# A change to a kernel

A Trainium2 kernel in Tile. Each change is traced through the code before it is run; then its result is given, and at the end why.

## The inputs

From the reference program:

~~~python
D_MODEL = 2048
BATCH = 1
SEQ = 512
DEPTH = 2
N_MIXERS = 2
N_ATTN_LAYERS = (DEPTH + 1) // 2
N_RWKV_LAYERS = DEPTH // 2
N_VRES_LAYERS = max(N_RWKV_LAYERS - 1, 0)
DA_HEAD_DIM = 128
DA_VALUE_DIM = 2 * DA_HEAD_DIM
DA_HEADS = D_MODEL // DA_VALUE_DIM
DA_WIDTH = DA_HEADS * DA_VALUE_DIM
DA_IN_COLS = 4 * DA_WIDTH
ROPE_THETA = 10000.0
Q_BLOCK = 128
RW_HEAD_DIM = 64
RW_HEADS = D_MODEL // RW_HEAD_DIM
RW_WIDTH = RW_HEADS * RW_HEAD_DIM
DECAY_RANK = max(32, int(round(1.8 * D_MODEL ** 0.5 / 32)) * 32)
ICLR_RANK = max(32, int(round(1.8 * D_MODEL ** 0.5 / 32)) * 32)
VRES_RANK = max(32, int(round(1.3 * D_MODEL ** 0.5 / 32)) * 32)
RW_IN_COLS = 4 * RW_WIDTH + DECAY_RANK + ICLR_RANK
RW_SPLITS = [RW_WIDTH, 2 * RW_WIDTH, 3 * RW_WIDTH, 4 * RW_WIDTH, 4 * RW_WIDTH + DECAY_RANK]
GN_EPS = 64e-5
NORM_EPS = 1e-6
kernel_name = "hybrid_diffattn_rwkv7_interleaved"
F32 = jnp.float32
~~~

The reference program's inputs, by name, type and shape:

~~~text
x: float32 [1, 512, 2048]
positions: int32 [1, 512]
norm_w: float32 [2, 2048]
da_w_in: float32 [1, 2048, 8192]
da_q_gain: float32 [1, 128]
da_k_gain: float32 [1, 128]
da_lam_q1: float32 [1, 128]
da_lam_k1: float32 [1, 128]
da_lam_q2: float32 [1, 128]
da_lam_k2: float32 [1, 128]
da_subln_w: float32 [1, 256]
da_w_out: float32 [1, 2048, 2048]
rw_w_in: float32 [1, 2048, 8384]
rw_mu: float32 [1, 8384]
rw_w0: float32 [1, 2048]
rw_decay_up: float32 [1, 96, 2048]
rw_a0: float32 [1, 2048]
rw_iclr_up: float32 [1, 96, 2048]
rw_k_k: float32 [1, 2048]
rw_k_a: float32 [1, 2048]
rw_r_k: float32 [1, 32, 64]
rw_gn_w: float32 [1, 2048]
rw_gn_b: float32 [1, 2048]
rw_w_out: float32 [1, 2048, 2048]
rw_vres_down: float32 [0, 2048, 64]
rw_vres_mu: float32 [0, 64]
rw_v0: float32 [0, 2048]
rw_vres_up: float32 [0, 64, 2048]
~~~

## The kernel

This version passes the check below. Parts that the changes do not touch are left out, as marked.

~~~python
import math
from contextlib import ExitStack
import numpy as np
import concourse.bacc as _bacc
import concourse.bass as bass
import concourse.tile as tile
from concourse import mybir
from concourse._compat import with_exitstack
from concourse.bass_utils import run_bass_kernel_spmd
from concourse.masks import make_identity
F32 = mybir.dt.float32
F32R = mybir.dt.float32r
# ... lines 13 to 19 left out
P = 128
# ... lines 21 to 23 left out
NT = T // P
NH = 8
# ... lines 26 to 45 left out
    y = sh[:].bitcast(F32)
    for i in range(3):
        nc.vector.tensor_mul(t[:], y, y)
        nc.vector.scalar_tensor_tensor(t[:], t[:], -0.5, v, ALU.mult, ALU.mult)
        o = out if i == 2 else y
        nc.vector.scalar_tensor_tensor(o, t[:], 1.5, y, ALU.add, ALU.mult)
def load_w(g, raw, block, k0, ks, queue=None):
    with g.tc.issue_after(g.last) if g.last and not queue else ExitStack():
        ld = (queue or g.nc.sync).dma_start(out=raw[:, ks, :], in_=block[:, k0 + ks.start : k0 + ks.stop, :])
    g.last = ld.ins if g.last and not queue else g.last
    return ld.ins
class Halves:
    def __init__(self, parts, n):
        self.parts, self.n = parts, n
    def __getitem__(self, at):
        return self.parts[at[1] // self.n][at[0], at[1] % self.n, at[2]]
@urgent
def split_w(g, block, kg, cols, k0, raw=None):
    nc = g.nc
    held = raw is not None and block is not None
    if raw is None:
        raw = g.wraw.tile([P, kg, cols], F32, name="wraw", tag="wraw")
        load_w(g, raw, block, k0, slice(0, kg))
    n = kg // 2
    his, los = [], []
    for k in range(0, kg, n):
        hi = g.wh.tile([P, n, cols], F32R, name="wh", tag="wh")
        lo = g.wl.tile([P, n, cols], F32R, name="wl", tag="wl")
        with ExitStack() as after:
            if held and k0 + k < 4:
                for ins in g.made[k0 + k - 1] if k0 + k else [g.made_prm]:
                    after.enter_context(g.tc.issue_after(ins))
            nc.scalar.copy(hi[:], raw[:, k : k + n])
            g.split = nc.vector.tensor_sub(lo[:], raw[:, k : k + n], hi[:].bitcast(F32)).ins
        his.append(hi)
        los.append(lo)
    return Halves(his, n), Halves(los, n)
def mm3(nc, out, aH, aL, bH, bL, start, stop, g=None, skip=False):
    for a, b, s, e in ((aH, bH, start, False), (aH, bL, False, False), (aL, bH, False, stop)):
        m = nc.tensor.matmul(out, a, b, start=s, stop=e, skip_group_check=skip)
        if g:
# ... lines 87 to 94 stand in the diff
            self.wait = next(self.steps, None)
        if g.state and g.later:
            with g.tc.issue_after(g.state.ins):
                g.later.pop(0)()
        g.state = None
        if self.wait is None:
            g.chains.remove(self)
    def finish(self, g):
        while self.wait is not None:
            with g.tc.issue_after(g.m.ins):
                self.step(g)
class Solve:
    def __init__(self, g, steps):
        self.steps = steps
        g.solve = self
        self.step(g)
    def step(self, g, m=None):
        g.at = m
        with g.tc.high_priority(offset=SOLVE):
            self.wait = next(self.steps, None)
        if self.wait is None:
            g.solve = None
    def finish(self, g):
        while self.wait is not None:
# ... lines 119 to 124 stand in the diff
            g.solve.step(g, m)
# ... lines 126 to 132 stand in the diff
    nc = g.nc
    pts = [g.pp.tile([P, 512], F32, name="pp", tag="pp") if t < npp else
           g.ps.tile([P, 512], F32, name="pt", tag="pb", bufs=2) for t in range(NT)]
    KG = 1024 // cols
    m = None
    for k0 in range(0, KT, KG):
        raw, fine = g.first.pop(0) if g.first else (None, False)
        if fine:
            more(1, None)
        wh, wl = split_w(g, block, KG, cols, k0, raw)
        slow = more and late and k0 + KG == KT
        by_k = fine or slow or 0 < k0 < KT - KG
        order = [(k, t) for k in range(KG) for t in range(NT)] if by_k else \
                [(k, t) for t in range(NT) for k in range(KG)]
        for i, (k, t) in enumerate(order):
            if more and (fine and i % 2 == 0 or i in (0, 2, 4)):
                more(1 + i // 2 if fine else k0 + (k + 1 + i % 4 // 2 if slow else KG + i // 2), m)
            kk = k0 + k
            s = slice(t * P, (t + 1) * P)
            m = mm3(nc, pts[t][:, :cols], aH[kk][:, s], aL[kk][:, s], wh[:, k, :], wl[:, k, :],
                    kk == 0, kk == KT - 1, g)
    return pts
def fetch_rows(g, pieces, queue, tag="junk", bufs=2):
    t = g.tmpc.tile([P, P], F32, name="prow", tag=tag, bufs=bufs)
    for r0, n, ap in pieces:
        queue.dma_start(out=t[r0 : r0 + n, :], in_=ap)
    return t
def load_rows(g, pieces, rows, queue=None, t=None, o=None):
    nc = g.nc
    t = t or fetch_rows(g, pieces, queue)
    ps = g.ps.tile([P, 512], F32, name="prp", tag="pa", bufs=2)
    nc.tensor.transpose(ps[:, :rows], t[:rows, :], g.ident[:rows, :rows])
    o = o or g.const.tile([P, rows], F32, name=f"prm{pieces[0][2].tensor.name}")
    g.made_prm = nc.vector.tensor_copy(o[:], ps[:, :rows]).ins
    return o
def rope_tables(g, aps):
    nc = g.nc
    c, tmp = g.lc, g.tmpc
    pos_i = tmp.tile([P, NT], I32, name="pos_i")
    nc.sync.dma_start(out=pos_i[:], in_=aps["positions"].rearrange("o (t p) -> (o p) t", p=P),)
    pos = tmp.tile([P, NT], F32, name="pos")
# ... lines 174 to 180 left out
    MAGIC = 12582912.0
    nc.vector.tensor_scalar(n[:], ang[:], 1.0 / (2 * math.pi), MAGIC, ALU.mult, ALU.add)
    nc.vector.tensor_scalar(n[:], n[:], MAGIC, None, ALU.subtract)
    rest = 2 * math.pi
    for bits in (4, 12, 20, None):
        part = rest if bits is None else math.floor(rest * 2 ** (bits - 2)) / 2 ** (bits - 2)
        rest -= part
        nc.vector.scalar_tensor_tensor(ang[:], n[:], -part, ang[:], ALU.mult, ALU.add)
    nc.vector.tensor_scalar(ang[:], ang[:], math.pi, -math.pi, ALU.min, ALU.max)
    sn = tmp.tile([P, NT, 64], F32, name="sn")
    cs = tmp.tile([P, NT, 64], F32, name="cs")
    nc.scalar.activation(sn[:], ang[:], AF.Sin)
    nc.scalar.activation(cs[:], ang[:], AF.Sin, scale=0.5)
    nc.vector.tensor_mul(cs[:], cs[:], cs[:])
    nc.vector.tensor_scalar(cs[:], cs[:], -2.0, 1.0, ALU.mult, ALU.add)
    g.C = c.tile([P, NT, 2, P], F32, name="ropeC")
    g.S = c.tile([P, NT, 2, P], F32, name="ropeS")
    for i, nm in enumerate(("da_q_gain", "da_k_gain")):
        gn = tmp.tile([P, P], F32, name="gain" + nm)
        nc.sync.dma_start(out=gn[:], in_=aps[nm][0].partition_broadcast(P))
        for t in range(NT):
            nc.vector.tensor_mul(g.C[:, t, i, 0:64], cs[:, t, :], gn[:, 0:64])
            nc.vector.tensor_mul(g.C[:, t, i, 64:128], cs[:, t, :], gn[:, 64:128])
            nc.vector.scalar_tensor_tensor(g.S[:, t, i, 0:64], sn[:, t, :], -1.0, gn[:, 64:128],
                                           ALU.mult, ALU.mult)
            nc.vector.tensor_mul(g.S[:, t, i, 64:128], sn[:, t, :], gn[:, 0:64])
def lambda_full(g, aps):
    nc = g.nc
    e = []
    for i in (1, 2):
        a = g.tmpc.tile([P, P], F32, name=f"lq{i}")
        b = g.tmpc.tile([P, P], F32, name=f"lk{i}")
        nc.sync.dma_start(out=a[:], in_=aps[f"da_lam_q{i}"][0].partition_broadcast(P))
        nc.sync.dma_start(out=b[:], in_=aps[f"da_lam_k{i}"][0].partition_broadcast(P))
        nc.vector.tensor_mul(a[:], a[:], b[:])
        s = g.tmpc.tile([P, 1], F32, name=f"ls{i}")
        nc.vector.reduce_sum(s[:], a[:], AX.X)
        nc.scalar.activation(s[:], s[:], AF.Exp)
        e.append(s)
    g.neglam = g.const.tile([P, 1], F32, name="neglam")
# ... lines 221 to 228 stand in the diff
def rope(g, q, t):
    nc, t1 = g.nc, q.t1s[t]
    t2 = g.work.tile([P, 512], F32, name="t2", tag="p1", bufs=1)
    for c in range(4):
        cs = slice(c * P, (c + 1) * P)
        nc.scalar.activation(t2[:, cs], t1[:, cs], AF.Square, scale=g.rstd0[:, t : t + 1],
                             accum_out=q.ss[:, t, c : c + 1])
    t1v = t1[:].rearrange("p (a b c) -> p a b c", a=2, b=2)
    t2v = t2[:].rearrange("p (a b c) -> p a b c", a=2, b=2)
    def tab(x, lo, hi):
        return x[:, t, :, None, lo:hi].to_broadcast([P, 2, 2, hi - lo])
    nc.vector.tensor_mul(t2v[:, :, :, 0:64], t1v[:, :, :, 64:128], tab(g.S, 0, 64))
    nc.vector.tensor_mul(t2v[:, :, :, 64:128], t1v[:, :, :, 0:64], tab(g.S, 64, 128))
    nc.vector.tensor_mul(t1v, t1v, tab(g.C, 0, P))
    nc.vector.tensor_add(t1[:], t1[:], t2[:])
def norm_qk(g, q):
    nc, ss, rr = g.nc, q.ss, q.rr
    nc.vector.tensor_scalar(ss[:], ss[:], 1.0 / P, EPS, ALU.mult, ALU.add)
    rsqrt(g, rr[:].rearrange("p t c -> p (t c)"), ss[:].rearrange("p t c -> p (t c)"), 4 * NT, "r16")
    nc.vector.tensor_mul(rr[:], rr[:], g.rstd0[:, :, None].to_broadcast([P, NT, 4]))
    nc.vector.tensor_scalar(q.sq[:], rr[:, :, 0:2], P ** -0.5, None, ALU.mult)
    for t in range(NT):
        for c in (2, 3):
            cs = slice(c * P, (c + 1) * P)
            nc.scalar.activation(q.t1s[t][:, cs], q.t1s[t][:, cs], AF.Copy, scale=rr[:, t, c : c + 1])
def head_qk(g, qk):
    q = QK(g)
    for t in range(NT):
        with g.tc.high_priority(offset=AHEAD):
            g.nc.scalar.copy(q.t1s[t][:], qk[t][:])
    for t in range(NT):
        rope(g, q, t)
    norm_qk(g, q)
    return q
def head_qkT(g):
    w = g.work
    return (w.tile([P, 4, T], F32R, name="qkT", tag="qkT", bufs=1),
            w.tile([P, 4, T], F32R, name="qkL", tag="qkL", bufs=1))
def keys(g, q, qkT, gap):
    for t in range(NT):
        turn_qk(g, q.t1s, *qkT, t)
        yield gap
def turn_qk(g, t1s, qkT, qkL, t):
    nc = g.nc
    pt = g.ps.tile([P, 512], F32, name="pt", tag="pb")
    for c in range(4):
        nc.tensor.transpose(pt[:, c * P : (c + 1) * P], t1s[t][:, c * P : (c + 1) * P], g.ident[:])
    ts = slice(t * P, (t + 1) * P)
    pv = pt[:].rearrange("p (c q) -> p c q", c=4)
    nc.scalar.copy(qkT[:, :, ts], pv)
    nc.vector.tensor_sub(qkL[:, :, ts], pv, qkT[:, :, ts].bitcast(F32))
class VG:
    def __init__(self, g):
        self.V = g.work.tile([P, NT, 256], F32R, name="V", tag="V", bufs=1)
        self.VL = g.work.tile([P, NT, 256], F32R, name="VL", tag="VL", bufs=1)
        self.G = g.work.tile([P, NT, 256], F32, name="G", tag="G", bufs=1)
    def convert(self, g, t, vg):
        nc, w, V, VL, G = g.nc, g.work, self.V, self.VL, self.G
# ... lines 287 to 292 left out
def attention(g, h, qkT, qkL, sq, vg, gap, rows=None, yT=None):
    nc, w = g.nc, g.work
    V, VL, G = vg.V, vg.VL, vg.G
    blocks = [Ctx() for _ in range(NT)]
    def scores(t):
# ... lines 298 to 302 left out
        for c in range(2):
            s = g.ps.tile([P, 512], F32, name="sc", tag="pa", bufs=2)
            ts = slice(t * P, (t + 1) * P)
            mm3(nc, s[:, :N], qkT[:, c, ts], qkL[:, c, ts], qkT[:, 2 + c, 0:N], qkL[:, 2 + c, 0:N], True, True)
# ... lines 307 to 321 left out
    def turn(t):
# ... lines 323 to 326 left out
        b.at = w.tile([P, 512], F32R, name="at", tag="at", bufs=1)
        b.al = w.tile([P, 512], F32R, name="al", tag="al", bufs=1)
        nc.scalar.copy(b.at[:, :N], pt[:, :N])
        nc.vector.tensor_sub(b.al[:, :N], pt[:, :N], b.at[:, :N].bitcast(F32))
    def weigh(t):
        b = blocks[t]
        o = g.ps.tile([P, 512], F32, name="o", tag="pc")
        for i in range(t + 1):
            bs = slice(i * P, (i + 1) * P)
            mm3(nc, o[:, :256], b.at[:, bs], b.al[:, bs], V[:, i, :], VL[:, i, :], i == 0, i == t)
# ... lines 337 to 343 left out
    def turn_y(t):
# ... lines 345 to 348 left out
        to = yT[:, :, ts] if yT is not None else w.tile([P, 2, P], F32, name="yT", tag="yT", bufs=1)
        for c in range(2):
            nc.scalar.activation(to[:, c, :], pt[:, c * P : (c + 1) * P], AF.Copy, scale=g.subw[:, c : c + 1])
        if yT is None:
# ... lines 353 to 366 left out
    if yT is not None:
# ... lines 368 to 378 left out
class Feed:
    def __init__(self, g, src, n, home):
        self.g, self.src, self.n, self.home, self.raw, self.rows = g, src, n, home, [], []
        self.load(6)
        self.split(4)
# ... lines 384 to 393 left out
class Tokens:
    def __init__(self, parts):
        self.parts = parts
    def __getitem__(self, at):
        return self.parts[at[1]][at[0], at[2]]
class Rows:
    def __init__(self, pairs, i):
        self.pairs, self.i = pairs, i
    def __getitem__(self, k):
        return self.pairs[k][self.i]
KP = 8
# ... lines 405 to 407 left out
class Seven:
    def __init__(self, g, aps):
        self.g, self.made = g, 0
        self.win = aps["da_w_in"]
        tags = [t for t in LOW for _ in range(LOW[t])]
        n = len(GROUPS)
        self.S = {nm: [g.low.tile([P, 2, 2, 256], F32R, name=nm, tag=t, bufs=LOW[t]) for t in tags[n * i : n * i + n]]
                  for i, nm in enumerate(("S1", "S2", "S4"))}
        self.T = g.work.tile([P, KP, 512], F32, name="T", tag="T", bufs=1)
    def banks(self):
        g = self.g
        self.B, self.A = [[g.pp.tile([P, 512], F32, name="pp", tag="pp") for _ in range(2)] for _ in range(2)]
        self.U, self.W = [[g.const.tile([P, 512], F32, name="u", tag=f"dd{i}{x}") for x in "HL"] for i in range(2)]
    def forms(self, n, _):
# ... lines 422 to 429 left out
    def form_sums(self, i):
# ... lines 431 to 433 left out
        tops, lows = [g.work.tile([P, 2, 512], F32, name="form", tag=("V", "VL", "G", "qkL")[(2 * i + x) % 3], bufs=1)
                      for x in range(2)]
        for o, kb in ((tops, k0), (lows, KP + k0)):
# ... lines 437 to 459 left out
    @property
    def ahead(self):
        return self.g.tc.high_priority(offset=AHEAD)
    def raw(self, n, k0, half, h):
        with self.ahead:
            raw = self.g.wraw.tile([P, n, 512], F32, name="wraw", tag="wraw")[:]
        self.fetch(raw, k0, half, h)
        return [raw]
    def prime(self, h):
        for k, n in GROUPS:
            self.fetch(self.T[:, k : k + n], KP + k, QH, h)
    def split(self, raws):
        g, out = self.g, []
        with self.ahead:
            for raw in raws:
                for k in range(raw.shape[1]):
                    hi = g.wh.tile([P, 512], F32R, name="wh", tag="wh")
                    lo = g.wl.tile([P, 512], F32R, name="wl", tag="wl")
                    g.nc.scalar.copy(hi[:], raw[:, k])
                    g.nc.vector.tensor_sub(lo[:], raw[:, k], hi[:].bitcast(F32))
                    out.append((hi, lo))
        return out
    def rows(self, k0, half):
        return lambda k, t: [x[k0 + k][:, half * 256 + t * P : half * 256 + t * P + P] for x in (self.g.hH, self.g.hL)]
    def form(self, nm):
        return lambda k, t: [self.S[nm][k // 2][:, k % 2, i, t * P : t * P + P] for i in range(2)]
    def product(self, out, lhs, raw, then=None, first=True, end=True):
        for k, n in GROUPS:
            raws = raw(k, n)
            for i, w in enumerate(self.split(raws)):
                for t in range(2):
                    mm3(self.g.nc, out[t][:], *lhs(k + i, t), w[0][:], w[1][:], first and k + i == 0,
                        end and k + i == KP - 1, self.g, True)
            if then:
                then(k, n, raws)
    def copy(self, out, ps):
        with self.g.tc.high_priority(offset=SCAN):
            for o, x in zip(out, ps):
                self.g.nc.scalar.copy(o[:], x[:])
    def take(self, out, x, y, op=ALU.add):
# ... lines 500 to 517 stand in the diff
            def then(k, n, raws):
                self.fetch(T[:, k : k + n], k0 + k, half, h, True)
            return then
        def renew(k, n, raws):
# ... lines 522 to 532 stand in the diff
            for i, x in enumerate(raws):
                self.fetch(x, k + i, QH, h, True)
        P1 = self.rows(0, 1), tile_of, grow(0, VH)
        P2 = self.rows(0, 0), keep, widen
        P3 = self.rows(KP, 0), lambda k, n: self.raw(n, KP + k, VH, h)
        P4 = self.form("S2"), tile_of, grow(KP, VH)
        P5 = self.rows(KP, 1), tile_of, renew
        P6 = self.form("S1"), lambda k, n: held[k // 2]
        P7 = self.form("S4"), tile_of, grow(0, QH)
        sub = ALU.subtract
# ... lines 543 to 549 stand in the diff
            self.copy(U, B)
            self.product(B, *P7)
# ... lines 552 to 557 stand in the diff
            self.take(W, W, A)
            self.product(A, *P6)
            self.take(q01, q01, B, sub)
            self.take(W, W, B)
            self.product(B, *P5)
            qkT = scores()
            late = (W, B)
# ... lines 565 to 570 stand in the diff
            self.product(A, *P4, first=False)
            self.copy(W, B)
            self.product(B, *P6)
            self.take(q01, q01, A, sub)
            self.take(W, W, A)
            self.product(A, *P5)
            qkT = scores()
# ... lines 578 to 584 stand in the diff
        with g.tc.high_priority(offset=AHEAD if h == NH - 1 else 0):
            for t, x in ((2, W[0]), (3, W[1]), (0, U[0]), (1, U[1])):
                vg.convert(g, t, x)
        self.A, self.B = B, A
        return qkT + (q.sq, vg)
NS = 6
KG = 2
PLACES = {"11": (0, 0), "12": (0, 1), "21": (1, 0), "22": (1, 1)}
def sum_forms(g, src, i, rows, homes):
    nc = g.nc
    for r, k0 in zip(rows, (i * KG, NS + i * KG)):
        nc.gpsimd.dma_start(out=r, in_=src[k0 * P : (k0 + KG) * P, :].rearrange("(k p) t -> p k t", p=P))
    (a, b), (c, d) = [(r[:, :, 0:256], r[:, :, 256:512]) for r in rows]
    out = {}
    for nm, o, x, y, op in (("S1", d, b, d, ALU.subtract), ("S3", b, a, b, ALU.subtract),
                            ("S2", d, d, a, ALU.subtract), ("S4", c, c, d, ALU.add)):
        with g.tc.issue_after(g.rowsplit):
            nc.vector.tensor_tensor(out=o, in0=x, in1=y, op=op)
        tags = homes[i][nm]
        n = KG if len(tags) < 2 * KG else 1
        if len(tags) == 1:
            pool, t, m = tags[0]
            both = pool.tile([P, 2, n, 256], F32R, name="f" + nm, tag=t, bufs=m)
            at = [both[:, 0], both[:, 1]]
        else:
            at = [x[0].tile([P, n, 256], F32R, name="f" + nm, tag=x[1], bufs=x[2])[:] if type(x) is tuple else x
                  for x in tags]
        out[nm] = []
        for x in range(KG // n):
            hi, lo, v = at[2 * x], at[2 * x + 1], o[:, x * n : (x + 1) * n]
            nc.scalar.copy(hi, v)
            nc.vector.tensor_sub(lo, v, hi.bitcast(F32))
            out[nm] += [(hi[:, k], lo[:, k]) for k in range(n)]
    return out
def add_w(g, raw, w, k0, c):
    g.nc.gpsimd.dma_start(out=raw, in_=w[c // 512, :, k0 : k0 + KG, :], accum_op=ALU.add)
def seven(g, w, load, rows, sums, c1, c2, acc, Ts, banks, done, begin=None):
    nc = g.nc
    def products(out, lhs, wt, first, end):
        for k in range(KG):
            for t in range(2):
                aH, aL = lhs(k, t)
                mm3(nc, out[t][:], aH, aL, wt[0][:, k, :], wt[1][:, k, :], first and k == 0, end and k == KG - 1,
# ... lines 628 to 630 left out
    def prod(out, i, form, raw, first=False, end=False):
# ... lines 632 to 637 left out
        products(out, lhs, wt, first, end)
    def plain(i, c, *outs):
        k0 = 2 * NS + i * KG
        wt = split_w(g, None, KG, 512, 0, load(k0, c))
        for out, t0, first, end in outs:
            products(out, block(k0, t0), wt, first, end)
# ... lines 644 to 647 left out
    N = NS // KG
    last = N - 1
    X, y, z = banks(0), banks(1), banks(2)
    for i in range(N):
        load_w(g, Ts[i], w[c1 // 512], i * KG, slice(0, KG))
        prod(X, i, "11", Ts[i], i == 0, i == last)
# ... lines 654 to 663 left out
    for i in range(N):
        prod(y, i, "S1", Ts[i], i == 0, i == last)
# ... lines 666 to 668 left out
    for i in range(N):
        prod(X, i, "S2", Ts[i], end=i == last)
# ... lines 671 to 682 left out
    for i in range(N):
        prod(X, i, "S3", b22[i], end=i == last)
# ... lines 685 to 687 left out
    for i in range(N):
        if i == last and begin:
            begin(g.m)
        prod(z, i, "22", Ts[i], i == 0, i == last)
    take("21", z)
    done("21")
def loader(g, w, homes):
    homes = list(homes)
    def load(k0, c):
        homes.append(homes.pop(0))
        pool, tag, bufs = homes[-1]
# ... lines 699 to 706 left out
def layer0(g, aps):
# ... lines 708 to 710 left out
    with ExitStack() as cx:
# ... lines 712 to 716 left out
        def load_x(xt, cs, at):
            with tc.issue_after(g.last) if g.last else ExitStack():
                g.last = nc.sync.dma_start(
                    out=xt[:, :, at], in_=aps["x"][0, :, cs].rearrange("(t p) c -> p t c", p=P)).ins
        def load_first(k0, ks, queue=None):
            return load_w(g, g.first[k0 // 2][0], aps["da_w_in"][0, 0], k0, ks, queue)
        warm = g.ps.tile([P, 512], F32, name="warm", tag="pa", bufs=2)
        def warm_up(n, m=None):
            for _ in range(n):
# ... lines 726 to 728 left out
        with tc.high_priority(offset=AHEAD):
            xs += [xp.tile([P, NT, 512], F32, name=f"x{cb}") for cb in range(4)]
            g.first += [(g.wraw.tile([P, 2, 512], F32, name="wraw", tag="wraw"), i == 0) for i in range(3)]
            at = lambda k, n: (xs[k // 4], slice(k * P, (k + n) * P), slice(k % 4 * P, (k % 4 + n) * P))
            load_x(*at(0, 1))
            warmed = warm_up(5)
            g.prm_a = load_rows(g, [(0, 32, aps["norm_w"].rearrange("l (k p) -> (l k) p", p=P))], 32, nc.scalar)
            first = load_first(0, slice(0, 1), nc.scalar)
# ... lines 737 to 739 left out
            with tc.issue_after(first):
                nc.scalar.copy(on[:], on[:])
            load_x(*at(1, 1))
            load_first(0, slice(1, 2))
            load_x(*at(2, 1))
            load_first(2, slice(0, 2))
            load_x(*at(3, 1))
            load_x(*at(4, 2))
            load_first(4, slice(0, 2))
            for k in range(6, KT, 2):
                load_x(*at(k, 2))
        g.last = None
        g.hH, g.hL, g.made = [], [], []
        def more(n, m):
            for k in range(len(g.hH), min(n, KT)):
                ps = g.ps.tile([P, 512], F32, name="xT", tag="pa", bufs=2)
                cb, c0 = k // 4, k % 4 * P
                for t in range(NT):
                    with tc.issue_after(m.ins if m else warmed):
                        last = nc.tensor.transpose(ps[:, t * P : (t + 1) * P], xs[cb][:, t, c0 : c0 + P], g.ident[:])
                if k == 0:
                    warm_up(7, last.ins)
                with tc.high_priority(offset=AHEAD):
                    g.made.append(make_h(g, ps, k))
        qk0 = unit_tok(g, g.hH, g.hL, aps["da_w_in"][0, 0], 512, more=more)
        sc = g.tmpc.tile([P, NT, 4], F32, name="ssc")
        for cb in range(4):
            for t in range(NT):
                junk = xp.tile([P, 512], F32, name="junkx", tag="junkx")
                with tc.issue_after(g.made[min(4 * cb + 4 + t, KT - 1)][0]):
                    nc.scalar.activation(junk[:], xs[cb][:, t, :], AF.Square, accum_out=sc[:, t, cb : cb + 1])
        nc.vector.reduce_sum(ss[:], sc[:], AX.X)
        nc.vector.tensor_scalar(ss[:], ss[:], 1.0 / D, EPS, ALU.mult, ALU.add)
        g.rstd0 = g.const.tile([P, NT], F32, name="rstd0")
        g.hrstd0 = g.const.tile([P, NT], F32, name="hrstd0")
        rsqrt(g, g.rstd0[:], ss[:], NT, "r4")
        nc.vector.tensor_scalar(g.hrstd0[:], g.rstd0[:], 0.5, None, ALU.mult)
        with tc.issue_after(g.made[9][0]), tc.issue_after(g.made[9][1]):
            rope_tables(g, aps)
            lambda_full(g, aps)
        g.subw = g.lc.tile([P, 2], F32, name="subw")
        nc.sync.dma_start(out=g.subw[:], in_=aps["da_subln_w"][0].rearrange("(c p) -> p c", p=P))
        with tc.issue_after(g.made[9][1]):
            nc.vector.tensor_scalar(g.subw[:], g.subw[:], 1.0 - LAMBDA_INIT, None, ALU.mult)
        g.mask = g.lc.tile([P, T], BF16, name="mask")
        nc.gpsimd.memset(g.mask[:], 0.0)
        nc.gpsimd.affine_select(out=g.mask[:], in_=g.mask[:], compare_op=ALU.is_ge, fill=NEG,
                                base=(NT - 1) * P, pattern=[[-1, T]], channel_multiplier=1)
    with ExitStack() as cx:
        g.work = cx.enter_context(tc.tile_pool(name="work", bufs=2))
        u = Seven(g, aps)
        q, qkT = head_qk(g, qk0), head_qkT(g)
        Chain(g, keys(g, q, qkT, 20), 112)
        vg = unit_tok(g, g.hH, g.hL, aps["da_w_in"][0, 1], 512, more=u.forms, late=False)
        for c in list(g.chains):
            c.finish(g)
        out = VG(g)
        for t in range(NT):
            out.convert(g, t, vg[t])
        before = qkT + (q.sq, out)
        g.tmpc = g.work
        Chain(g, rwkv_consts(g, aps))
# ... lines 802 to 808 stand in the diff
                    Tt[:, k % 4])
        rows = feed.rows
        ch = Chain(g, attention(g, NH - 1, *before, 22, rows, Tt[:, 4:6]), 12)
        def all_rows(n, m):
            feed(n, m)
            if n >= KT - 1:
                ch.finish(g)
        yH, yL = Rows(rows, 0), Rows(rows, 1)
        g.ssx = g.const.tile([P, NT, 4], F32, name="ssx")
        g.hH, g.hL, xs = [], [], []
        def new_x(cb):
            w = g.work
            if cb < 2:
                xq = w.tile([P, NT, 512], F32, name="xq", tag=("qkT", "qkL")[cb], bufs=1)
            elif cb == 2:
                xq = Tokens([w.tile([P, 512], F32, name="xq", tag="t1", bufs=4) for _ in range(NT)])
            else:
                both = [w.tile([P, 2, 512], F32, name="xq", tag=t, bufs=1) for t in ("VL", "V")]
                xq = Tokens([x[:, i] for x in both for i in range(2)])
            for t in range(NT):
                nc.sync.dma_start(out=xq[:, t, :], in_=aps["x"][0, t * P : (t + 1) * P, cb * 512 : cb * 512 + 512])
            xs.append(xq)
            return xq
        def store_x(cb, t):
            xr = xs[cb][:, t, :]
            junk = g.ps.tile([P, 512], F32, name="junkx", tag="pb")
            with tc.high_priority(offset=SCAN if cb > 1 else 0):
                nc.scalar.activation(junk[:], xr, AF.Square, accum_out=g.ssx[:, t, cb : cb + 1])
            nc.scalar.dma_start(out=g.xd[t * P : (t + 1) * P, cb * 512 : cb * 512 + 512], in_=xr)
        sums = []
        one = lambda *tags: [(g.const if t[:2] == "dd" else g.low if t in LOW else g.work, t, LOW.get(t, 1))
                             for t in tags]
        homes = ({"S1": one("dd0H", "dd0L"), "S2": one("BKT"), "S4": one("BKT"), "S3": one("VS")},
                 {"S1": one("VS"), "S2": one("AR"), "S4": one("AR"), "S3": one("AR")},
                 {"S1": one("BK"), "S2": one("LT"), "S4": one("dd1H", "dd1L"), "S3": one("p0", "p1")})
        def all_sums(n, _):
            if n >= 4 * len(sums) + 2 and len(sums) < NS // KG:
                sums.append(sum_forms(g, g.yd, len(sums), [Tt[:, 2 * i : 2 * i + 2] for i in range(2)], homes))
        for cb in range(2):
            pts = unit_tok(g, yH, yL, aps["da_w_out"][cb], 512, more=(all_rows, all_sums)[cb],
                           late=cb == 0)
# ... lines 850 to 859 left out
        def banks(i):
            if i < 2:
                return [g.pp.tile([P, 512], F32, name="pp", tag="pp") for _ in range(2)]
            return [g.ps.tile([P, 512], F32, name="z", tag="pa", bufs=2) for _ in range(2)]
        load = loader(g, aps["da_w_out"], ((g.wraw, "wraw", 3), (g.work, "G", 1), (g.wraw, "wraw", 3),
                                              (g.wraw, "wraw", 3)))
        rs = g.work.tile([P, NT], F32, name="rs1", tag="al", bufs=1)
        ss = g.work.tile([P, NT], F32, name="ss1", tag="yT", bufs=1)
# ... lines 868 to 888 left out
        def half_h(k, half, m, bank=(g.ps, "pa", 2)):
            ps = bank[0].tile([P, 512], F32, name="xT", tag=bank[1], bufs=bank[2])
            for i in range(2):
                xq, c0 = xs[(k + i) // 4], (k + i) % 4 * P
                for t in range(2):
                    tt, at = 2 * half + t, (2 * i + t) * P
                    if c0 == 0 and half:
                        scale((k + i) // 4, tt)
                    with tc.issue_after(m.ins) if m else ExitStack():
                        nc.tensor.transpose(ps[:, at : at + P], xq[:, tt, c0 : c0 + P], g.ident[:])
# ... lines 899 to 920 left out
        for i, (k, half) in enumerate(turns):
# ... lines 922 to 935 left out
        for i in range(2):
            m = shift_mix(g, pts[i], RK, g.mut[:, i : i + 1], g.omut[:, i : i + 1], "t1", 4)
# ... lines 938 to 941 left out
def make_h(g, ps, col, k=None, half=None):
# ... lines 943 to 946 left out
    s = slice(0, T) if half is None else slice(256 * half, 256 * half + 256)
    hh, hl = [x[-1 if k is None else k][:, s] for x in (g.hH, g.hL)]
# ... lines 949 to 952 left out
def split_act(g, src, pool, tag):
    nc = g.nc
    hh = pool.tile(list(src.shape), F32R, name="sH" + tag, tag=tag + "H", bufs=1)
    hl = pool.tile(list(src.shape), F32R, name="sL" + tag, tag=tag + "L", bufs=1)
# ... lines 957 to 959 left out
def unit_chan(g, block, cols, step=P, more=None, behind=(), pts=None):
    nc = g.nc
    n = cols // step
    pts = pts or [g.pp.tile([P, 512], F32, name="pp", tag="pp") for _ in range(n)]
    KG = 8 if cols == P else 4
    m = None
    for k0 in range(0, KT, KG):
        wh, wl = split_w(g, block, KG, cols, k0)
        for k, c in [(k, c) for k in range(KG) for c in range(n)]:
            s = slice(c * step, (c + 1) * step)
            kk = k0 + k
            if more and c == 0:
                more(kk + 2, m)
            m = mm3(nc, pts[c][:step, :], wh[:, k, s], wl[:, k, s], g.hH[kk][:], g.hL[kk][:],
                    kk == 0, kk == KT - 1, g)
            for at, follow in behind:
                if 3 * kk + 3 == at:
# ... lines 977 to 979 left out
def shift_mix(g, ps, rows, mu, omu, tag, bufs=2):
    nc, w = g.nc, g.work
# ... lines 982 to 992 left out
def rwkv_consts(g, aps):
# ... lines 994 to 997 left out
    pbs = [(16 * i, 16, r16(r)) for i, r in enumerate(rows)]
# ... lines 999 to 1022 left out
    for nm, first, second in (("bk_s0", "hkk", "hka"), ("bk_b0", "hkk", "omka"),
                              ("bk_s1", "hka", "hkk"), ("bk_b1", "omka", "hkk")):
        o = c.tile([P, 16], F32, name="prm_" + nm)
        nc.vector.tensor_copy(o[:C], g.prm[first][:C])
# ... lines 1027 to 1029 left out
def rwkv_masks(g):
# ... lines 1031 to 1047 left out
    bones = g.work.tile([P, P], F32, name="bones", tag="X", bufs=1)
# ... lines 1049 to 1063 left out
def soon(g, pieces=None):
    pieces = g.soon if pieces is None else pieces
    while pieces:
        pieces.pop(0)()
def stage1(g, j, k, up):
    nc, w = g.nc, g.work
# ... lines 1070 to 1073 left out
    for i, nm in enumerate(("hw0", "ha0")):
# ... lines 1075 to 1100 left out
    def queries():
        soon(g)
        nc.vector.tensor_mul(p.f[:], p.f[:], k[:])
        nc.vector.scalar_tensor_tensor(p.AR[:, :, 0, :], ch(k[:]), col("nkk"), p.E[:, :, 0:C], ALU.mult, ALU.mult)
        nc.vector.tensor_mul(l[:], ch(k[:]), l[:])
        g.soon.append(scales)
# ... lines 1107 to 1110 left out
    def keys():
        soon(g)
        nc.vector.tensor_mul(p.BK[:], p.BK[:], l[:, :, None, :].to_broadcast([P, NC_, 2, C]))
        k2 = w.tile([P, T], F32, name="k2", tag="thg", bufs=1)
        nc.scalar.activation(k2[:], k[:], AF.Square, scale=col("kk"))
        p.k2 = split_act(g, k2[:], w, "x")
        nc.vector.tensor_add(p.gam[:, 0 : NC_ - 1], m[:, 0 : NC_ - 1], m[:, 1:NC_])
        nc.scalar.activation(p.gam[:, 0 : NC_ - 1], p.gam[:, 0 : NC_ - 1], AF.Exp)
    g.later += [decays, queries, keys]
# ... lines 1120 to 1129 left out
def gram(g, j, p):
    nc, w, BK = g.nc, g.work, p.BK
    p.G = w.tile([P, NC_, 2, 2, C], F32, name="G1", tag="G1", bufs=2)
    halves = []
    for c0, tag in ((0, "pb"), (4, "pc")):
        gp = [g.ps.tile([P, 512], F32, name="gp", tag=tag, bufs=2) for _ in range(2)]
# ... lines 1136 to 1156 left out
def norms(g, j, p, m):
    nc, w = g.nc, g.work
# ... lines 1159 to 1189 left out
def behind(g, ins, m=None):
    m = m or g.at
# ... lines 1192 to 1194 left out
def t_solve(g, j, p):
    nc, w = g.nc, g.work
# ... lines 1197 to 1234 left out
def t_first(g, j, p):
    nc, w = g.nc, g.work
# ... lines 1237 to 1239 left out
    N = NC_ * HALF
# ... lines 1241 to 1244 left out
    for _, _, _, hi in BLOCKS:
        nc.scalar.copy(p.X[hi], px[hi, :N].rearrange("p (c s) -> p c s", c=NC_))
    for h, b0, _, _ in BLOCKS:
        r_ = slice(b0, b0 + C)
        nc.scalar.copy(p.G[r_, :, 0, h, :], p.AR[r_, :, 0, :])
def t_second(g, j, p):
    nc, TT, px = g.nc, g.TT[j % 2], p.px
    N = NC_ * HALF
# ... lines 1253 to 1256 left out
    for h, b0, lo, _ in BLOCKS:
        nc.scalar.copy(TT[lo, :, h, HALF:C], px[lo, N:].rearrange("p (c s) -> p c s", c=NC_))
GAP_X, GAP_T = 19, 8
def stage_v(g, j, p, vps):
    nc, w = g.nc, g.work
# ... lines 1262 to 1269 left out
def turn_values(g, p):
    nc, w, v = g.nc, g.work, p.v
# ... lines 1272 to 1279 left out
def gate(g, j, gps, tag="v"):
    nc, w = g.nc, g.work
# ... lines 1282 to 1286 left out
def gated(g, j, p, gt, last=False):
    assert p.done
    g.nc.vector.tensor_mul(gt[:], gt[:], p.y[:])
    if last:
# ... lines 1291 to 1293 left out
def chain(g, j, p, delay, gap, gap_s, others=(), whole=False):
    def steps():
# ... lines 1296 to 1301 left out
    p.chain = Chain(g, steps(), delay)
    return p.chain
def scan_pair(g, j, p, gap, gap_s, others):
    nc, w, VS = g.nc, g.work, p.VS
# ... lines 1306 to 1348 left out
def outputs(g, j, p):
    nc = g.nc
    p.Y = [g.ps.tile([P, 512], F32, name="Y", tag="pc", bufs=2) for _ in range(2)]
    place = lambda h, c: p.Y[h][c % 2 * C : c % 2 * C + C, c // 2 * C : c // 2 * C + C]
    for c in range(NC_):
        for h, _ in HEADS:
# ... lines 1355 to 1360 left out
def centre(g, p):
    nc, w, Y = g.nc, g.work, p.Y
# ... lines 1363 to 1369 left out
def normal(g, p):
    nc, w, yc = g.nc, g.work, p.yc
# ... lines 1372 to 1392 left out
def layer1(g, aps):
    nc, tc = g.nc, g.tc
    with ExitStack() as cx:
        g.lc = cx.enter_context(tc.tile_pool(name="lc1", bufs=1))
        g.work = cx.enter_context(tc.tile_pool(name="work1", bufs=2))
        rwkv_masks(g)
        w = g.work
        g.ys = [w.tile([P, T], F32, name="y", tag="y", bufs=4) for _ in range(4)]
# ... lines 1401 to 1425 left out
        for j in range(D // P):
# ... lines 1427 to 1457 left out
            def finished(m, i=j - LAG):
                with tc.issue_after(m.ins):
                    gated(g, i, pairs[i], held)
                g.ys.extend((held, pairs[i].y))
            if j:
                gps = proj(3, j - 1, behind=[(36, finished)] if j >= LAG else ())
                held = gate(g, j - 1, gps, None)
# ... lines 1465 to 1467 left out
        gts = [held, gate(g, j, proj(3, j), "E")]
# ... lines 1469 to 1491 left out
        def all_sums(n, _):
            if n >= 4 * len(sums) + 2 and len(sums) < NS // KG:
                if sums:
                    both = w.tile([P, 2, KG, 512], F32, name="frow", tag="G1", bufs=2)
                    frow = [both[:, i] for i in range(2)]
                else:
                    frow = [g.low.tile([P, KG, 512], F32, name="frow", tag=t, bufs=1)[:] for t in ("LT", "BK")]
                sums.append(sum_forms(g, g.yd2, len(sums), frow, homes))
        yH, yL = Rows(rows, 0), Rows(rows, 1)
        for cb in range(2):
            cs = slice(cb * 512, (cb + 1) * 512)
            pts = unit_tok(g, yH, yL, aps["rw_w_out"][cb], 512, 2, more=(all_rows, all_sums)[cb],
                           late=cb == 0)
            for t in range(NT):
                if not cb:
                    xr = w.tile([P, 512], F32, name="xr1", tag=("r", "k", "th0", "th1")[t], bufs=1)
                elif t % 2 == 0:
                    xr = wide = g.low.tile([P, 2, 512], F32, name="xr1", tag="AR", bufs=3)
                xr = wide[:, t % 2, :] if cb else xr
                nc.sync.dma_start(out=xr[:], in_=g.xd[t * P : (t + 1) * P, cs])
                nc.vector.tensor_add(xr[:], xr[:], pts[t][:])
                nc.scalar.dma_start(out=aps["out"][t * P : (t + 1) * P, cs], in_=xr[:])
        acc = {}
        for nm in ("11", "21", "22", "12"):
            t, c = PLACES[nm]
            a = g.low.tile([P, 2, 512], F32, name="acc", tag="AR", bufs=3)
            nc.sync.dma_start(out=a[:], in_=g.xd[t * 256 : t * 256 + 256, 1024 + c * 512 : 1536 + c * 512].rearrange(
                "(t p) c -> p t c", p=P))
            acc[nm] = [a[:, i, :] for i in range(2)]
        def done(nm):
            t, c = PLACES[nm]
            for i, a in enumerate(acc[nm]):
                r0 = (2 * t + i) * P
                nc.scalar.dma_start(out=aps["out"][r0 : r0 + P, 1024 + c * 512 : 1536 + c * 512], in_=a)
        def banks(i):
            if i == 0:
                return [g.pp.tile([P, 512], F32, name="pp", tag="pp") for _ in range(2)]
            return [g.ps.tile([P, 512], F32, name="pt", tag=("pb", "pc")[i - 1], bufs=2) for _ in range(2)]
        Ts = [flat(x) for x in g.TT] + [g.low.tile([P, KG, 512], F32, name="T2", tag="BK", bufs=1)]
        load = loader(g, aps["rw_w_out"], ((g.wraw, "wraw", 3), (w, "G1", 2), (g.wraw, "wraw", 3), (g.low, "LT", 1),
                                              (g.wraw, "wraw", 3), (w, "G1", 2)))
        seven(g, aps["rw_w_out"], load, rows, sums, 1024, 1536, acc, Ts, banks, done)
@with_exitstack
# ... lines 1535 to 1541 stand in the diff
    g.wl = ctx.enter_context(tc.tile_pool(name="wlp", bufs=4))
    g.low = ctx.enter_context(tc.tile_pool(name="low", bufs=1))
    g.const = ctx.enter_context(tc.tile_pool(name="const", bufs=1))
    g.wraw = ctx.enter_context(tc.tile_pool(name="wrawp", bufs=3))
    g.small = ctx.enter_context(tc.tile_pool(name="small", bufs=3))
    dr = ctx.enter_context(tc.tile_pool(name="dr", bufs=1, space=DRAM))
    g.yd = dr.tile([D, T], F32, name="yd")
    g.yd2 = dr.tile([D, T], F32, name="yd2")
    g.xd = aps["x1"] if "x1" in aps else dr.tile([T, D], F32, name="xd")
    g.nd = dr.tile([2, 2, 2, NG, NC_, HALF], F32, name="nd")
    g.ident = g.const.tile([P, P], F32, name="ident")
    make_identity(nc, g.ident)
    for n, layer in ((4, layer0), (2, layer1)):
        with tc.tile_pool(name="pp", bufs=n, space=PSUM) as g.pp, \
                tc.tile_pool(name="ps", bufs=1, space=PSUM) as g.ps:
            layer(g, aps)
_INS = ["x", "positions", "norm_w", "da_w_in", "da_q_gain", "da_k_gain", "da_lam_q1", "da_lam_k1", "da_lam_q2",
        "da_lam_k2", "da_subln_w", "da_w_out", "rw_w_in", "rw_mu", "rw_w0", "rw_decay_up", "rw_a0", "rw_iclr_up",
        "rw_k_k", "rw_k_a", "rw_r_k", "rw_gn_w", "rw_gn_b", "rw_w_out"]
ORDERS = {1: (1, 0, 2), 2: (2, 1, 0, 3), 3: (2, 3, 1, 0, 4), 4: (4, 2, 1, 0, 3, 5)}
def kernel(**inputs):
    nc = _bacc.Bacc("TRN2", target_bir_lowering=False, num_devices=1, dynamic_dma_scratch_size=1024)
    arrays, aps = {}, {}
    given = {n: np.ascontiguousarray(inputs[n]) for n in _INS}
    blocks = lambda a, *n: np.ascontiguousarray(a.reshape(KT, P, *n).transpose(*ORDERS[len(n)]))
    win, given["rw_lora"] = np.split(given["rw_w_in"][0], [4 * D], axis=1)
    given["da_w_in"] = blocks(given["da_w_in"][0], 2, 2, NH, 256).reshape(NH, 2, P, KT, 512)
    given["rw_w_in"] = blocks(win, 4, D // P, P)
    given["rw_lora"] = blocks(given["rw_lora"], 2 * RK)
    for n in ("da_w_out", "rw_w_out"):
        given[n] = blocks(given[n][0], 4, 512)
    given["inv_freq"] = (np.float32(10000.0) ** (-np.arange(0, P, 2, dtype=np.float32) / np.float32(P))).astype(
        np.float32)
    for n, a in given.items():
        arrays[f"in_{n}_dram"] = a
        aps[n] = nc.dram_tensor(f"in_{n}_dram", a.shape, mybir.dt.from_np(a.dtype), kind="ExternalInput").ap()
    aps["out"] = nc.dram_tensor("out_0_dram", (T, D), F32, kind="ExternalOutput").ap()
    with tile.TileContext(nc) as tc:
        body(tc, nc, aps)
    r = run_bass_kernel_spmd(nc, [arrays], core_ids=[0])
    return r.results[0]["out_0_dram"].reshape(1, T, D)
~~~

## The check

Each version is built for the chip and then run in the instruction-level simulator with its race detector on. The run must end, and the outputs must be finite and agree with the reference within bounds. A version can fail by a data race, a semaphore race, a deadlock, NaN or inf, wrong values, a read of memory that it has not written, or a refusal by the build. The simulator fills memory that was never written with NaN and refuses most reads of bytes that still belong to an earlier tile. Tile gives a tile its slot at its first write; tiles of one tag take their slots in the order in which the code first writes them, while other ready work may be reordered; a deadlock over slots is found when the kernel is built.

## Change 1, to the kernel above

~~~diff
--- before.py
+++ after.py
@@ -87,8 +87,8 @@
             tick(g, m)
     return m
 class Chain:
-    def __init__(self, g, steps, delay=0):
-        self.steps, self.wait = steps, delay
+    def __init__(self, g, steps, delay=0, at=0):
+        self.steps, self.wait, self.at = steps, delay, at
         g.chains.append(self)
     def step(self, g):
         with g.tc.high_priority(offset=SCAN):
@@ -119,6 +119,7 @@
             self.step(g)
 def tick(g, m):
     g.m = m
+    g.ticks += 1
     if g.solve:
         g.solve.wait -= 1
         if g.solve.wait <= 0:
@@ -126,7 +127,7 @@
     if g.chains:
         c = g.chains[0]
         c.wait -= 1
-        if c.wait <= 0:
+        if c.wait <= 0 and g.ticks >= c.at:
             with g.tc.issue_after(m.ins):
                 c.step(g)
 def unit_tok(g, aH, aL, block, cols, npp=NT, more=None, late=True):
@@ -221,8 +222,9 @@
     nc.vector.tensor_sub(g.neglam[:], e[1][:], e[0][:])
     nc.vector.tensor_scalar(g.neglam[:], g.neglam[:], LAMBDA_INIT, None, ALU.subtract)
 class QK:
-    def __init__(self, g):
-        self.t1s = [g.work.tile([P, 512], F32, name="t1", tag="t1", bufs=4) for _ in range(NT)]
+    def __init__(self, g, n=NT):
+        self.more = lambda n: [g.work.tile([P, 512], F32, name="t1", tag="t1", bufs=4) for _ in range(n)]
+        self.t1s = self.more(n)
         self.sq = g.small.tile([P, NT, 2], F32, name="sq", tag="sq")
         self.ss = g.small.tile([P, NT, 4], F32, name="ss", tag="ss", bufs=2)
         self.rr = g.small.tile([P, NT, 4], F32, name="rr", tag="rr", bufs=2)
@@ -500,18 +502,17 @@
         with self.g.tc.high_priority(offset=SCAN):
             for o, a, b in zip(out, x, y):
                 self.g.nc.vector.tensor_tensor(out=o[:], in0=a[:], in1=b[:], op=op)
-    def queries(self, q):
+    def queries(self, q, last):
         for t in range(NT):
             rope(self.g, q, t)
         norm_qk(self.g, q)
         qkT = head_qkT(self.g)
-        Chain(self.g, keys(self.g, q, qkT, 9), 56)
+        turning = Chain(self.g, keys(self.g, q, qkT, 4 if last else 9), 1, self.g.ticks + 32)
+        self.turning = None if last else turning
         return qkT
     def head(self, h):
         g, A, B, U, W, T = self.g, self.A, self.B, self.U, self.W, self.T
-        q = QK(g)
-        q01, q23 = q.t1s[:2], q.t1s[2:]
-        held = []
+        q, q01, q23, held = QK(g, 0), [], [], []
         def tile_of(k, n):
             return [T[:, k : k + n]]
         def grow(k0, half):
@@ -522,11 +523,12 @@
             if h + 1 < NH:
                 self.fetch(T[:, k : k + n], KP + k, QH, h + 1)
         def keep(k, n):
-            if k:
+            if k + n < KP:
                 held.append(self.raw(n, k, VH, h))
             else:
+                q23.extend(q.more(2))
                 held.append([x[:, None, :] for x in q23])
-                for i, x in enumerate(held[0]):
+                for i, x in enumerate(held[-1]):
                     self.fetch(x, k + i, VH, h)
             return held[-1]
         def widen(k, n, raws):
@@ -543,7 +545,8 @@
         def scores():
             self.take(q01, q01, A if h == 1 else B)
             self.take(q23, A if h == 1 else B, W, sub)
-            return self.queries(q)
+            q.t1s = q01 + q23
+            return self.queries(q, h == NH - 1)
         if h == 1:
             self.product(B, *P3)
             self.product(A, *P2)
@@ -552,6 +555,7 @@
             self.copy(W, A)
             self.take(U, U, A)
             self.product(A, *P1)
+            q01.extend(q.more(2))
             self.copy(q01, B)
             self.take(q01, q01, W, sub)
             self.product(B, *P4)
@@ -565,6 +569,7 @@
         else:
             self.product(B, *P7)
             self.product(A, *P2, end=False)
+            q01.extend(q.more(2))
             self.copy(q01, B)
             self.product(B, *P1)
             self.copy(U, A)
@@ -578,7 +583,7 @@
             self.product(B, *P3)
             self.take(W, W, A)
             late = (U, B)
-        for c in list(g.chains):
+        for c in [c for c in g.chains if c is not self.turning]:
             c.finish(g)
         vg = VG(g)
         self.take(late[0], *late)
@@ -802,7 +807,7 @@
         g.chains[0].step(g)
         u.banks()
         for h in range(1, NH):
-            Chain(g, attention(g, h - 1, *before, 37), 28 if h > 1 else 1)
+            Chain(g, attention(g, h - 1, *before, 36), 14 if h > 1 else 1)
             before = u.head(h)
         Tt = g.work.tile([P, KP, 512], F32, name="Tt", tag="T", bufs=1)
         feed = Feed(g, g.yd, KT - 2, lambda k: g.work.tile([P, T], F32, name="yr", tag="t1", bufs=4)[:] if k & 4 else
@@ -1535,7 +1540,7 @@
 def body(ctx, tc, nc, aps):
     g = Ctx()
     g.nc, g.tc = nc, tc
-    g.last, g.first = None, []
+    g.last, g.first, g.ticks = None, [], 0
     g.chains, g.later, g.soon, g.late, g.state, g.solve = [], [], [], [], None, None
     g.hp = ctx.enter_context(tc.tile_pool(name="hp", bufs=16))
     g.wh = ctx.enter_context(tc.tile_pool(name="whp", bufs=4))
~~~

### Trace

1. The hunks, in order.
 - `Chain` gains `at=0`. `tick` adds one to `g.ticks` and gates a step on `g.ticks >= c.at`.
 - `QK(g, n=NT)` gains `more`, which makes `t1` tiles (pool `work`, tag `t1`, bufs 4, [128,512] F32).
 - `queries` gives the turning chain delay 1, start `ticks + 32`, gap 9 (4 for the last head), and records `self.turning`.
 - `head` starts with `QK(g, 0)` and empty `q01`, `q23`.
 - `keep` puts `q23` in the last group instead of the first; the other groups take `wraw` (bufs 3).
 - `scores` joins `q01 + q23`. Both branches extend `q01` before `copy(q01, B)`.
 - The finish loop skips `self.turning`.
 - Attention delay goes from 28 to 14 and gap from 37 to 36. `body` sets `g.ticks = 0`.

2. Names. `g.ticks` is set in `body` before either layer, so the first `tick` finds it. `self.turning` is set in `queries`, and both branches of `head` call `scores()` before the finish loop reads it. With `None` (h = 7) the filter keeps every chain. `q01` and `q23` are only extended, never rebound, so the closures see the same lists. Other chains have `at=0`, always met. Closed.

3. Ticks. `mm3` ticks once per matmul. A `product` covers KP = 8 values of k, 2 of t and 3 matmuls: 48 ticks. For h ≥ 2 the order is P7, P2, P1, P4, P6, P5, scores, P3: scores at tick 288 of the head, end at 336. For h = 1 scores follows the seventh product, at 336, with nothing after it.

4. Who writes `t1` before each read? `keep` at the last group runs `q23.extend(q.more(2))`, then fetches both with `self.fetch(x, k + i, VH, h)`; `widen` accumulates QH into them after the split. `held[k // 2]` in P6 implies groups of two: k = 0, 2, 4 give `held[0..2]` from `wraw`, and k = 6 gives `held[3]` = `q23`. `k + n < KP` is 2, 4, 6 < 8 true, then 8 < 8 false. Each group sees its own rows, as `k + i` is 6 and 7. `held[-1]` is the entry just appended. `x[:, None, :]` is [128,1,512], so `split` loops once per tile. Closed by the index equality of `keep` and P6.

5. Does anything overwrite `q23` between P2 and P6? Its next writer is `self.take(q23, ..., W, sub)` in `scores`, after P5, and P6 precedes P5 in both branches. `q01` is created before `self.copy(q01, B)`, its first write, and the takes that read it come later. `q.t1s = q01 + q23` is set before `queries` runs `rope` over t = 0..3, and the token order 0,1 then 2,3 is what it was.

6. `wraw`: three slots. P2 held three groups before (k = 2, 4, 6) and holds three now (0, 2, 4), until P6. Between P2 and P6 the products use `tile_of` on `T`, with no `raw`. P3, the other user, comes before P2 at h = 1 and after P6 otherwise. A fourth live `wraw` never arises.

7. The riskiest part: the turning chain now outlives its head, so old `t1` tiles are read while the next head wants slots. Are those reads traced before the new first writes?
 - h = 1 to 2: scores at the end of head 1, `at` is 32 ticks into head 2. The turning chain is at the front, because attention 0 and the constants were finished. Steps come at ticks 32, 41, 50, 59, and at 68 it ends.
 - In head 2 the first new `t1` write is P2's last group: 48 + 6·6 = tick 84. All four `turn_qk` reads are traced by 59.
 - Middle head, h = 3: `at` is tick 320, and attention 2 may stand ahead in `g.chains`. If it is still there at 336, it is finished first, and turning begins at tick 1 of head 4: 1, 10, 19, 28. If attention ends early, turning starts sooner still. Both are ahead of 84.
 The transposes depend only on work traced before them, so the slots are freed without needing the new tiles. No cycle forms.

8. Order of first writes in tag `t1`: `q23` in P2, then `q01` after it, in both branches. Before, `QK(g)` made all four in one call, but slots go by first write. Could attention take a `t1` slot in left-out lines? The earlier code kept all four occupied from `q23`'s load and `q01`'s copy until the turning near the head's end while attention ran, so such a use would already have stalled it. New tiles live for less of the head. No further competitor appears; `yr` and `xq` come after head 7.

9. Is `qkT`/`qkL` (bufs 1) written while attention h-1 still reads it? Both are first written in `turn_qk`. `tick` serves only `g.chains[0]`, and attention h-1 was appended before turning h. Turning h therefore steps only after attention h-1 is removed, whether by ticks or by `finish`. Question answered by `c = g.chains[0]`.

10. Is `qkT` of head h read by attention h before it is written? `before = u.head(h)` now returns tiles not yet written. Attention is a generator, since its `Chain` calls `next`, and it is appended behind the pending turning chain. Its body starts after the turning chain is removed: in head 2 at 68 + 14 = 82. The finish loop of head 2 cannot finish attention 1 ahead of turning 1: turning 1 ended at 68, and `self.turning` by then names turning 2. The writes stand first in program order, and the read dependencies follow them.

11. Last head. `last` makes `self.turning = None`. Turning 7 may step at ticks 320, 324, 328, 332 if attention 6 is gone; otherwise the finish loop takes attention 6, then turning 7, in list order. `Chain.finish` ignores `at`, so a late gate cannot hang it. Attention 7 then starts with complete `qkT`, and the `t1`, `qkT` and `qkL` tiles of the tail come after these reads.

12. V, VL, G (bufs 1). `vg = VG(g)` and `convert` come after the finish loop, which still finishes attention h-1, their last reader. Only turning is left open, and it touches `t1`, `ident`, `qkT`, `qkL` and a `pb` bank. With attention delayed to 82 in head 2, more of it may be drained at the end of the head; that costs time only. `sq` has bufs 3 with two heads live; `ss` and `rr` end their use in `norm_qk`.

13. PSUM. `turn_qk` takes `pb`, and chains run one at a time, so `pb` tiles are opened and drained in chain order. Banks A and B are read by takes traced before the next head's P7. The drain stays a ScalarE copy and a VectorE subtract of one bank. The Trainium skill's PSUM page says two engines on one bank and quadrant at once collide; here the subtract also reads `qkT` written by the copy, which orders them. No new operand form and no new space arise.

14. Weighing. Nothing found makes a fault. The riskiest access is the reuse of `t1` by `q23` in head 2 while the previous head's turning is pending: tick 59 against tick 84, and it holds in every head. The late writing of `qkT` is closed by the front-of-list rule. What remains is left-out code in `attention` and `fetch`. The forecast is a pass.

Verdict before the run: it passes the check (chance of passing: 90 in 100).

### Result

The version passed the check.

## Why change 1 passed

A near version read memory that it had not written, or went out of bounds:

~~~text
RuntimeError: Attempt to read data for sbuf tensor t1_1481 (id: 287) accessed memory that's potentially conflicting with
  - t1_719 (line 226, id: 141)
~~~

From that version to this one:

~~~diff
--- before.py
+++ after.py
@@ -529,5 +529,5 @@
                 q23.extend(q.more(2))
                 held.append([x[:, None, :] for x in q23])
-                for i, x in enumerate(held[0]):
+                for i, x in enumerate(held[-1]):
                     self.fetch(x, k + i, VH, h)
             return held[-1]
~~~

The place that could most easily break is `keep`. Before the change, `q23` was the first group, so `held[0]` named it. Now `k + n < KP` sends k = 0, 2 and 4 to `self.raw` and only k = 6 to the new `t1` tiles, which makes `q23` the fourth entry. `for i, x in enumerate(held[-1]):` takes the entry just appended and loads rows 6 and 7 into the tiles that the product then splits.

The near version differs only in `enumerate(held[0])`. At k = 6 that is the `wraw` group of k = 0, so the fetch goes there, while the new `t1` tiles are returned with no write. The message reports a read of `t1_1481` in memory that conflicts with the earlier `t1_719`. The read is likely the `split` of those tiles, since the message names tiles and no instruction. The rule is the checker's: it refuses most reads of bytes that still belong to an earlier tile. Before the change the same words were safe, because `held[0]` was `q23`.

The delayed turning also holds: in head 2 its last `t1` read is traced at tick 59, ahead of the first new `t1` tile at 48 + 36 = 84.

On a chip. No chip run of this version is shown, and a pass in the simulator leaves that open.

The trace in hindsight. The forecast was right. Step 4 decided it: "`held[-1]` is the entry just appended" is exactly what separates this version from the near one. One sentence is false: step 8 says that new tiles live for less of the head. `q23` does start later (tick 84, not 48), but `q01` starts where it did, and both pairs of head 1 are now read into the next head (to tick 59 in head 2), where the old finish loop had turned them by the head's end. This does no harm, because the next attention waits behind the turning chain and the new `t1` tiles start at 84. The conclusions of the other steps hold. The recount agrees: 48 ticks a product, scores at 288 or 336, turning at 32, 41, 50, 59, and `q23` at 84. Step 14 ranks the `t1` reuse timing above the writer of `q23`, but step 4 had closed that writer. Step 4 infers groups of two from `held[k // 2]`, since `GROUPS` and `fetch` are left out. Step 8 rests on left-out `attention` lines and on an argument from the earlier version. The pass settles both doubts for the checker.

To carry over. When a change moves a special entry of a list from the first loop trip to the last, check each fixed index such as `held[0]` and confirm that the load still writes the tiles returned to the reader.
